# A change to a kernel

A Trainium2 kernel in raw Bass. Each change is traced through the code before it is run; then its result is given, and at the end why.

## The inputs

From the reference program:

~~~python
D_MODEL = 1024
BATCH = 1
SEQ = 256
DEPTH = 1
DEC_BATCH = 8
DEC_SEQ = 1
PAST_LEN = 2048
PAGE_SIZE = 128
D_CONV = D_MODEL
CONV_W = 3
N_RET_HEADS = 4
RET_DK = D_MODEL // N_RET_HEADS
RET_DV = 2 * RET_DK
RET_QK = N_RET_HEADS * RET_DK
RET_VDIM = N_RET_HEADS * RET_DV
RET_CHUNK = 128
ROPE_BASE = 10000.0
N_EXPERTS = 32
TOP_K = 4
D_FF = D_MODEL
SWIGLU_ALPHA = 1.702
SWIGLU_LIMIT = 7.0
EXPERT_BLOCK = 128
NORM_EPS = 1e-5
SPLIT_WIDTHS = (D_CONV, D_CONV, D_CONV, RET_QK, RET_QK, RET_VDIM, RET_VDIM, D_MODEL, D_MODEL)
N_IN_COLS = sum(SPLIT_WIDTHS)
kernel_name = "hybrid_conv_retention_moe_step"
_drawn_inputs = setup_inputs
def setup_inputs(seed: int = 0) -> dict:
    key = jax.random.key(seed)
    ks = jax.random.split(key, 20)
    f32 = jnp.float32
    nrm = lambda k, s, sc: jax.random.normal(k, s, f32) * sc
    return {
        "x_prompt": nrm(ks[0], (BATCH, SEQ, D_MODEL), 1.0),
        "x_sample": nrm(ks[1], (DEC_BATCH, DEC_SEQ, D_MODEL), 1.0),
        "state_conv": nrm(ks[2], (DEPTH, DEC_BATCH, CONV_W - 1, D_CONV), 0.5),
        "state_ret": nrm(ks[3], (DEPTH, DEC_BATCH, N_RET_HEADS, RET_DK, RET_DV), 0.1),
        "norm1": 1.0 + nrm(ks[4], (DEPTH, D_MODEL), 0.02),
        "w_in": nrm(ks[5], (DEPTH, D_MODEL, N_IN_COLS), D_MODEL ** -0.5),
        "conv_w": nrm(ks[6], (DEPTH, CONV_W, D_CONV), CONV_W ** -0.5),
        "w_a": nrm(ks[7], (DEPTH, D_CONV, D_MODEL), D_CONV ** -0.5),
        "w_b": nrm(ks[8], (DEPTH, RET_VDIM, D_MODEL), RET_VDIM ** -0.5),
        "w_o": nrm(ks[9], (DEPTH, D_MODEL, D_MODEL), D_MODEL ** -0.5),
        "norm2": 1.0 + nrm(ks[10], (DEPTH, D_MODEL), 0.02),
        "w_router": nrm(ks[11], (DEPTH, D_MODEL, N_EXPERTS), D_MODEL ** -0.5),
        "b_router": nrm(ks[12], (DEPTH, N_EXPERTS), 0.01),
        "w_e1": nrm(ks[13], (DEPTH, N_EXPERTS, D_MODEL, 2 * D_FF), D_MODEL ** -0.5),
        "b_e1": nrm(ks[14], (DEPTH, N_EXPERTS, 2 * D_FF), 0.02),
        "w_e2": nrm(ks[15], (DEPTH, N_EXPERTS, D_FF, D_MODEL), D_FF ** -0.5),
        "b_e2": nrm(ks[16], (DEPTH, N_EXPERTS, D_MODEL), 0.02),
        "norm_f": 1.0 + nrm(ks[17], (D_MODEL,), 0.02),
    }
def setup_inputs(seed=0):
    import zlib
    import numpy as np
    out = dict(_drawn_inputs(seed))
    spreads = {}
    factors = {'b_router': 2.813, 'b_e1': 5.501, 'b_e2': 6.277, 'norm_f': 2.87}
    for name, (base, spread) in spreads.items():
        noise = np.random.default_rng([zlib.crc32(name.encode()), seed]).standard_normal(out[name].shape)
        drawn = base * np.exp(spread * noise) if base else spread * noise
        out[name] = __import__('jax').numpy.asarray(drawn.astype(out[name].dtype))
    for name, factor in factors.items():
        out[name] = (out[name] * factor).astype(out[name].dtype)
    return out
~~~

## The kernel

This version passes the check below. Parts that the changes do not touch are left out, as marked.

~~~python
import concourse.bass as bass
from concourse import mybir
from contextlib import ExitStack
import numpy as np
F32 = mybir.dt.float32
BF16 = mybir.dt.bfloat16
I32 = mybir.dt.int32
ALU = mybir.AluOpType
ACT = mybir.ActivationFunctionType
AX = mybir.AxisListType
D = 1024
LP = 256
NS = 8
T = LP + NS
TT = 3
ROWS = (128, 128, NS)
KD = D // 128
H = 4
DK = D // H
DV = 2 * DK
NV = DV // 128
PAST = 2048
E = 32
TOP = 4
SLOTS = 64
PAIRS = E // 2
MAX_ROUNDS = -(-T // SLOTS)
ALPHA = 1.702
LIMIT = 7.0
EPS = 1e-5
PRIMED = 1
ADDS = 5
ADD_BANKS = (3, 6, 7, 4, 2)
TURN_BANKS = (5, 3)
Y_BANKS = (4, 2)
ADD_TILES = ((0, 0), (0, 1), (1, 0), (1, 1))
TILE_ORDER = (2, 0, 1)
EARLY = 128 + NS
TURNED_AT = (0, EARLY, 128)
SPLITS = ((0, 2, 0, D), (0, 0, 0, D), (1, 2, 0, D), (1, 0, 0, D),
          (0, 1, 0, D // 2), (0, 1, D // 2, D), (1, 1, 0, D // 2), (1, 1, D // 2, D))
RANKED = 4096.0
NO_LOGIT = 3.0e38
RING = 12
CH = 2048
MIXER_CHUNKS = 5 * RING
W1_CHUNKS = 4
W2_CHUNKS = W1_CHUNKS // 2
W1_KS, W2_FS = KD // W1_CHUNKS, KD // W2_CHUNKS
PAIR_CHUNKS = 2 * (W1_CHUNKS + W2_CHUNKS)
WIDE = W1_KS * 2 * D
SLOT_CHUNKS = WIDE // CH
RING_SLOTS = RING // SLOT_CHUNKS
WIDE_SLOTS = RING_SLOTS + 2
FIRST_ORDER = (0, 1, 2, 3, 6, 4, 5, 7, 8, 9, 10, 11)
SECOND_ORDER = (0, 1, 2, 3, 4, 5, 6, 7, 10, 11, 8, 9)
FIRST_HALVES = (5, 7)
COUNTED = PAIR_CHUNKS - 4
QUARTERS = 4
QUARTER_BANKS = (2, 0, 1, 2)
EPS_SUM, LAST_SUM, REST_SUM = 3, 4, 5
SQUARES = 6
SPARE_PAIRS = 2
SPARE_PARTS = 5
RAW_PARTS = 4
SUMS_BEHIND = 5
RAW_KS = KD // RAW_PARTS
WARMING = 10
WHOLE_CHUNKS = PAIR_CHUNKS - 2
SCRATCH = 2048
ARENA = 21672
OPENED = 7 * 512
C_ID = 0
C_KDEC = C_ID + 128
C_SLOT = C_KDEC + 2 * H
C_THR = C_SLOT + SLOTS
C_PICK = C_THR + MAX_ROUNDS
C_COS = C_PICK + E + 2
C_SIN, C_COSK, C_SINK = C_COS + T, C_COS + 2 * T, C_COS + 3 * T
C_MASK = C_COS + 4 * T
N_CONST = C_MASK + H * LP
TABLE_PARTS = (0, C_COS, C_MASK, N_CONST)
W_CB, W_CC, W_CH, W_Q, W_K, W_V, W_G, W_GA, W_GB = (0, 1024, 2048, 3072, 4096, 5120, 7168, 9216, 10240)
R_STATE, R_CONV, R_NORM, R_NORM2, N_PAR = 0, 2 * NS, 2 * NS + 3, 2 * NS + 4, 2 * NS + 5
def gamma(h):
    return 1.0 - 2.0 ** (-5 - h)
def shape_constants():
# ... lines 88 to 90 left out
    inv = f(10000.0) ** (-np.linspace(0.0, 1.0, 128, dtype=f))
    ang = (pos[None, :] * inv[:, None]).astype(f)
    c[:, C_COS:C_COS + T] = np.cos(ang)
    c[:, C_SIN:C_SIN + T] = np.sin(ang)
# ... lines 95 to 98 left out
    for h in range(H):
        d = q[None, :] - p[:, None]
        c[:, C_MASK + h * LP:C_MASK + (h + 1) * LP] = np.where(d >= 0, gamma(h) ** np.maximum(d, 0), 0.0)
        for t in range(2):
# ... lines 103 to 109 left out
def rows_before():
    p = np.arange(128)
    return (p[:, None] < p[None, :]).astype(np.float32)
def mixer_parts():
    def columns(name, row, c, last):
        return [(name, row + 512 * half, c, last) for half in range(2)]
    for g in range(2):
        yield from columns("w_in", 0, W_Q + 512 * g, ("proj", ("q", g), 3))
# ... lines 118 to 130 left out
    for g in range(2):
        for half in range(2):
            yield from columns("w_b", D * half, 512 * g, ("proj", ("wb", g), 3))
    for g in range(2):
        yield from columns("w_o", 0, 512 * g, ("wo", 1, g))
def ring_position(pair, n):
    if pair < SPARE_PAIRS:
        return None if n >= WHOLE_CHUNKS else WHOLE_CHUNKS * pair + n
    return PAIR_CHUNKS * pair - 2 * SPARE_PAIRS + n
def is_wide(pair):
    return SPARE_PAIRS <= pair < PAIRS - 2
def slot_of(pair, n):
    return ring_position(pair, n) % WIDE_SLOTS
def round_of_fillings():
    count, nth = [0] * WIDE_SLOTS, {}
    for pair in range(PAIRS):
        for n in range(PAIR_CHUNKS):
            if ring_position(pair, n) is not None and (n % 2 == 0 or not is_wide(pair)):
                at = slot_of(pair, n)
                count[at] += 1
                nth[pair, n] = count[at]
    return nth, count
FILLING, ROUND_FILLINGS = round_of_fillings()
LOOP_FILLINGS = 2 * PAIR_CHUNKS // WIDE_SLOTS
assert all(FILLING[pair + 2, n] == FILLING[pair, n] + LOOP_FILLINGS
           for pair in range(SPARE_PAIRS, PAIRS - 3) for n in range(0, PAIR_CHUNKS, 2))
def laid_out_mixer(inputs):
    parts = [inputs[name][0, row:row + 512, c:c + 512].reshape(4, 128, 512).transpose(1, 0, 2)
             for name, row, c, _ in mixer_parts()]
    return np.ascontiguousarray(np.stack(parts)).reshape(MIXER_CHUNKS, 128, CH)
def laid_out_experts(inputs):
    w1 = np.asarray(inputs["w_e1"][0]).reshape(PAIRS, W1_CHUNKS, 2 * W1_KS, 128, 2 * D).transpose(0, 1, 3, 2, 4)
    w2 = np.asarray(inputs["w_e2"][0]).reshape(PAIRS, W2_CHUNKS, 2 * W2_FS, 128, D).transpose(0, 1, 3, 2, 4)
    out = np.empty((PAIRS, PAIR_CHUNKS // 2, 128, 2 * WIDE), np.float32)
    out[:, :W1_CHUNKS].reshape(w1.shape)[...] = w1
    out[:, W1_CHUNKS:].reshape(w2.shape)[...] = w2
    by_columns = w2[-1, -1].reshape(128, KD, 2, QUARTERS, 128).transpose(0, 3, 1, 2, 4)
    out[-1, -1].reshape(by_columns.shape)[...] = by_columns
    return out
def along_partitions(rows):
    return np.ascontiguousarray(rows.T.reshape(KD, 128, len(rows)).transpose(1, 0, 2))
def laid_out_rows(inputs):
    return along_partitions(np.concatenate((inputs["state_conv"][0].reshape(2 * NS, D), inputs["conv_w"][0],
                                            inputs["norm1"], inputs["norm2"])))
def laid_out_tail(inputs):
    p = np.arange(128)
    same_row = (p[:, None] % 32 == p[None, :] % 32).astype(np.float32)
    return np.concatenate([same_row, np.repeat(inputs["norm_f"].reshape(4, 256), 32, axis=0)], axis=1)
PROJ_BANKS = 3
RS_BANK, TURN_BANK, SUM_BANK = 3, 4, 5
FIRST_BANKS = (3, 4, 6, 7)
DEFERRED = (3,)
LATE = (0, 1, 2)
INSIDE = 2
LATE_WORDS = 2 * (INSIDE * DV + len(LATE) * DK)
LATE_PAIR = 3
LATE_BASE = 16
STEP_EVERY = 5.0
SUMMED = 4
VALUES_TO_STEP = 14.0
CONV_ORDER = (("cc", 0), ("ch", 0), ("cc", 1), ("cb", 0), ("ch", 1))
def mixer_order():
    main = []
    def proj(name, work=3.6):
        main.extend([(("proj", name, j), work) for j in range(4)])
# ... lines 196 to 248 left out
    at = {e: i for i, e in enumerate(order)}
# ... lines 250 to 255 left out
    count, plan = [0] * 8, {}
    def use(name, bank):
        count[bank] += 1
        plan[name] = (bank, count[bank])
# ... lines 260 to 296 left out
def build(nc, a, o):
# ... lines 298 to 300 left out
    with ctx:
        def sb(name, shape, dt=F32):
            return ctx.enter_context(nc.sbuf_tensor(name, shape, dt))
        def sem(name):
            return ctx.enter_context(nc.semaphore(name))
        ring = sb("ring", [128, RING, CH])
# ... lines 307 to 321 left out
        def view(at, *dims):
            n = int(np.prod(dims))
            assert at + n <= ARENA
            v = arena[:, at:at + n]
            if len(dims) == 2:
                v = v.rearrange("p (a b) -> p a b", a=dims[0])
            if len(dims) == 3:
                v = v.rearrange("p (a b c) -> p a b c", a=dims[0], b=dims[1])
            return v
# ... lines 331 to 353 left out
        S = [view(17480 + 1024 * n, 2, DV) for n in range(3)]
        vb = [view(20552 + 512 * n, DV) for n in range(2)]
        cc = view(8704, 4, T)
        U = view(9760, 4, T + 2)
# ... lines 358 to 380 left out
        P = view(2048, TT * 2 * SLOTS // 2).bitcast(BF16).rearrange("p (t s) -> p t s", s=SLOTS)
# ... lines 382 to 411 left out
        psum = [ctx.enter_context(nc.psum_tensor(f"bank{n}", [128, 512], F32)) for n in range(8)]
# ... lines 413 to 416 left out
        def mask(h, n):
            return cst[:, C_MASK + h * LP:C_MASK + h * LP + n]
        v_kept_dram = nc.dram_tensor("v_kept", (H, 128, 2, DV), F32, kind="Internal").ap()
        k_kept_dram = nc.dram_tensor("k_kept", (H, 128, 2, DK), F32, kind="Internal").ap()
        late_dram = nc.dram_tensor("late", (128, LATE_WORDS), F32, kind="Internal").ap()
        def v_dram_of(h):
            return late_dram[:, 2 * DV * h:2 * DV * (h + 1)].rearrange("p (t v) -> p t v", t=2) if h < INSIDE else v_kept_dram[h]
        def k_dram_of(h):
            at = 2 * INSIDE * DV + 2 * DK * h
            return late_dram[:, at:at + 2 * DK].rearrange("p (t k) -> p t k", t=2) if h in LATE else k_kept_dram[h]
        v_dram = nc.dram_tensor("v_decode", (H, NS, DV), F32, kind="Internal").ap()
        chunk = [sem(f"chunk{n}") for n in range(RING)]
        slot_in = [chunk[SLOT_CHUNKS * n] for n in range(RING_SLOTS)] + [sem("rT_slot_in"), sem("merged_slot_in")]
# ... lines 430 to 461 left out
        late_in, late_done, late_read, late_out = raw_in
# ... lines 463 to 472 left out
        half_used = sem("half_used")
# ... lines 474 to 487 left out
        def fill(pe, name):
            bank, n = plan[name]
            if n > 1:
                pe.wait_ge(emptied[bank], n - 1)
            return psum[bank]
        def fills(ins, name):
            ins.then_inc(filled[plan[name][0]], 1)
        def read(eng, name):
            bank, n = plan[name]
            eng.wait_ge(filled[bank], n)
            return psum[bank]
        def empties(ins, name):
            ins.then_inc(emptied[plan[name][0]], 1)
        def was_read(eng, name):
            bank, n = plan[name]
            eng.wait_ge(emptied[bank], n)
        def was_filled(eng, name):
            bank, n = plan[name]
            eng.wait_ge(filled[bank], n)
# ... lines 507 to 510 left out
        def quarter_is_done(eng, r, it, q):
            if q % 2 == 0:
                eng.wait_ge(quarter_done, 2 * r + q // 2 + 1)
            elif q == 1:
                eng.wait_ge(chunk_used, COUNTED * it + COUNTED)
            else:
                eng.wait_ge(down_done, 2 * it + 2)
        def bank_of_quarter(t, q):
            return psum[((6, 7), (4, 5))[t][q % 2]][:, 0:256]
        def bank_of_logits(t):
            return "last_logits" if t == 1 else "logits"
        w_mixer, w_pairs = a["w_mixer"], a["w_pairs"]
        @block.sync
        def _(sp):
            def load_tables(n):
                c = slice(TABLE_PARTS[n], TABLE_PARTS[n + 1])
                sp.dma_start(cst[:, c], a["tables"][:, c]).then_inc(cst_in[n], 16)
            mixer = [last for *_, last in mixer_parts()]
            assert len(mixer) == MIXER_CHUNKS
            def slot_free(n):
                was_filled(sp, mixer[n])
            def load_first(k):
                n, c = k // 4, slice(512 * (k % 4), 512 * (k % 4 + 1))
                sp.dma_start(ring[:, n, c], w_mixer[n][:, c]).then_inc(first_w[k], 16)
            sp.dma_start(par[:, :, :], a["rows"]).then_inc(par_in, 16)
# ... lines 536 to 559 left out
                    else:
                        sp.wait_ge(chunk_used, COUNTED * it + (2 * (W1_CHUNKS - 1) + (W2_CHUNKS - 1) * e + part + 1))
            def load_spare(pair, parts):
                src = w_pairs[pair, PAIR_CHUNKS // 2 - 1][:, WIDE:2 * WIDE]
                for part in parts:
                    if part < len(spare):
                        dst, c = spare[part], slice(D * part, D * (part + 1))
                    else:
                        at = D * len(spare) + 512 * (part - len(spare))
                        dst, c = (spare_low, spare_high)[part - len(spare)], slice(at, at + 512)
                    sp.dma_start(dst, src[:, c]).then_inc(spare_in, 16)
            def load_opened(pair):
                src = w_pairs[pair, WHOLE_CHUNKS // 2][:, 0:WIDE]
                sp.dma_start(opened[:, :], src[:, 0:OPENED]).then_inc(opened_in, 16)
                sp.dma_start(short[:, :], src[:, OPENED:WIDE]).then_inc(opened_in, 16)
            def load_pair(it, pair, number, fresh=False, r=None):
                def is_free(n):
                    position = ring_position(number, n)
                    if n >= WIDE_SLOTS:
                        used(it, n - WIDE_SLOTS)
                    elif number == 0:
                        if not fresh:
                            return
                        if n < RING_SLOTS:
                            for part in range(SLOT_CHUNKS):
                                slot_free(MIXER_CHUNKS - RING + SLOT_CHUNKS * n + part)
                        elif n == RING_SLOTS:
                            was_filled(sp, ("proj", ("wb", 1), 3))
                        else:
                            was_filled(sp, ("wo", 1, 1))
                            was_filled(sp, "logits")
                            was_filled(sp, "last_logits")
                    else:
                        before = position - WIDE_SLOTS - ring_position(number - 1, 0)
                        used(it - 1, before)
                for n in FIRST_ORDER if number == 0 else SECOND_ORDER if number == 1 else range(PAIR_CHUNKS):
                    src = w_pairs[bass.ds(pair, 1), n // 2].rearrange("o p n -> p (o n)")
                    mine = src[:, WIDE * (n % 2):WIDE * (n % 2 + 1)]
                    if ring_position(number, n) is None:
                        if number > 0:
                            used(it - 1, n)
                        if number > 0 or not fresh:
                            if n == WHOLE_CHUNKS:
                                if number == 0:
                                    sp.wait_ge(late_out, 16 * len(LATE) * r + LATE_BASE)
                                load_opened(number)
                            else:
                                load_spare(number, range(SPARE_PARTS))
                        continue
                    at = slot_of(number, n)
                    dst = slots[at]
                    if number == PAIRS - 1 and n >= PAIR_CHUNKS - 2 * W2_CHUNKS:
                        is_free(n)
                        mine_in = piece[n - (PAIR_CHUNKS - 2 * W2_CHUNKS)]
                        for f in range(W2_FS):
                            sp.dma_start(dst[:, D * f:D * (f + 1)], mine[:, D * f:D * (f + 1)])\
                                .then_inc(mine_in[f] if f < W2_FS - 1 else slot_in[at], 16)
                    elif not is_wide(number):
                        if number == 0 and fresh and n == WIDE_SLOTS:
                            sp.wait_ge(xn2_ready, 4)
                            load_spare(0, (2,))
                        if number == 0 and fresh and n in FIRST_HALVES:
                            for half in range(2):
                                if n == RING_SLOTS - 1 and half == 0:
                                    sp.wait_ge(half_used, 1)
                                elif n == RING_SLOTS - 1 or half == 0:
                                    was_filled(sp, ("wo", 1, 1))
                                else:
                                    is_free(n)
                                cols = slice(WIDE // 2 * half, WIDE // 2 * (half + 1))
                                sp.dma_start(dst[:, cols], mine[:, cols]).then_inc(slot_in[at], 16)
                            continue
                        is_free(n)
                        sp.dma_start(dst, mine).then_inc(slot_in[at], 16)
                        if number == 0 and fresh and n == 4:
                            was_filled(sp, ("hT", 2, 0))
                            sp.wait_ge(xn2_ready, 1)
                            sp.wait_ge(hs_ready, 4)
                            load_spare(0, (0,))
                    elif n % 2 == 0:
                        is_free(n + 1)
                        sp.dma_start(wide_slots[at // 2], src).then_inc(slot_in[at], 16)
            def load_tail(r):
                sp.wait_ge(late_done, 2 * len(LATE) * (r + 1) + LATE_BASE)
                sp.dma_start(tail, a["tail"]).then_inc(tail_in, 16)
                sp.dma_start(nfb, a["norm_f"].rearrange("(o n) -> o n", o=1).to_broadcast([128, D])).then_inc(tail_in, 16)
            def load_late(r):
                used(r * PAIRS + SPARE_PAIRS - 1, WHOLE_CHUNKS)
                sp.dma_start(opened[:, 0:LATE_WORDS], late_dram).then_inc(late_in, 16)
                used(r * PAIRS + SPARE_PAIRS - 1, PAIR_CHUNKS - 1)
                sp.dma_start(late_v[INSIDE], v_kept_dram[LATE[INSIDE]]).then_inc(late_in, 16)
            def store_late(r):
                sp.wait_ge(late_read, 2 * len(LATE) * (r + 1) + LATE_BASE)
                for i, h in enumerate(LATE):
                    sp.dma_start(o["ret_prompt"][0, 0, h].rearrange("(k p) v -> p k v", p=128), late_st[i]).then_inc(late_out, 16)
            def load_rest(r):
                for pair in range(1, 4):
                    load_pair(r * PAIRS + pair, pair, pair)
                    if pair == LATE_PAIR - 1:
                        load_late(r)
                with sp.Fori(2, PAIRS // 2 - 1) as two:
                    load_pair(r * PAIRS + two * 2, two * 2, 4)
                    load_pair(r * PAIRS + two * 2 + 1, two * 2 + 1, 5)
                load_tail(r)
                for pair in range(PAIRS - 2, PAIRS):
                    load_pair(r * PAIRS + pair, pair, pair)
                store_late(r)
            was_filled(sp, ("rsT", H - 1))
            sp.wait_ge(router_ready, 1)
            load_opened(0)
            sp.wait_ge(prepared, 1)
            load_spare(0, (1, 3, 4))
            load_pair(0, 0, 0, fresh=True)
            load_rest(0)
            sp.wait_ge(rounds_ready, 1)
            rounds = sp.value_load(rounds_i[0:1, 0:1], min_val=1, max_val=MAX_ROUNDS)
            with sp.If(rounds > 1):
                with sp.Fori(1, rounds) as r:
                    sp.wait_ge(down_done, 2 * PAIRS * r)
                    load_pair(r * PAIRS, 0, 0, r=r)
                    load_rest(r)
            sp.wait_ge(kept_read, 2 * len(DEFERRED))
            sp.dma_start(o["ret_prompt"][0, 0, DEFERRED[0]].rearrange("(k p) v -> p k v", p=128), st_kept[0]).then_inc(kept_out, 16)
            for t in range(2):
                sp.wait_ge(y_scaled, t + 1)
                if t == 0:
                    sp.wait_ge(y_last, 1)
                    sp.dma_start(o["y_prompt"][0, 0:128, :], hx[:, 0, :]).then_inc(y_out, 16)
                else:
                    sp.dma_start(y_by_quarter[:, :, 2:4, :], by_quarter[:, 1, :, 2:4, :]).then_inc(y_out, 16)
            sp.wait_ge(hs_out, 1)
            sp.wait_ge(late_out, 16 * len(LATE) * rounds + LATE_BASE)
            for j in range(2):
                sp.dma_start(o["y_sample"][:, 0, 256 * j:256 * (j + 1)], hs[32 * j:32 * j + NS, :]).then_inc(y_out, 16)
            sp.wait_ge(y_out, 16 * 7)
            sp.wait_ge(kept_out, 16 * len(DEFERRED))
        @block.gpsimd
        def _(pool):
# ... lines 698 to 708 left out
            def load(n):
                h, b = divmod(n, NS)
                if n >= 3:
                    pool.wait_ge(S_out[n % 3], 16 * (n // 3))
                    pool.wait_ge(S_read, n - 2)
                pool.dma_start(S[n % 3], src[b, h].rearrange("(k p) v -> p k v", p=128)).then_inc(S_in[n % 3], 16)
            def load_v(n):
                h, b = divmod(n, NS)
                if b == 0:
                    pool.wait_ge(vs_out[h % 2], 64 * (h // 2 + 1))
                if n >= 2:
                    pool.wait_ge(S_new, n - 1)
                pool.dma_start(vb[n % 2], v_dram[h, b:b + 1, :].to_broadcast([128, DV])).then_inc(vb_in[n % 2], 16)
# ... lines 722 to 738 left out
            for n in range(3):
                pool.wait_ge(S_out[n], 16 * len(range(n, total, 3)))
            pool.dma_start(hx[0:NS, 2, :], a["x_sample"][:, 0, :]).then_inc(x_in[2], 16)
            was_filled(pool, ("rs", H - 1))
# ... lines 743 to 760 left out
            def rest(i):
                part, t, lo, hi = SPLITS[i]
                n = ROWS[t]
                pool.wait_ge(part_ready, i + 1)
                is_part = xp[:, t, part, lo:hi] if t < 2 else sample_part[0:n, part, :]
                if part == 0:
                    src, dst = xn2[t][0:n, lo:hi], xn2[t][0:n, lo:hi]
                else:
                    src, dst = xn2[t][0:n, lo:hi], xp[:, t, 2, lo:hi] if t < 2 else sample_part[0:n, 2, :]
                    pool.wait_ge(rest_ready, SPLITS.index((0, t, lo, hi)) + 1)
                pool.tensor_tensor(dst, src, is_part, ALU.subtract).then_inc(rest_ready, 1)
            for i in range(4):
                rest(i)
# ... lines 774 to 801 left out
        def _(ac):
# ... lines 803 to 913 left out
            def norm2(t):
                n = ROWS[t]
                ac.activation(squares2[t][0:n, :], hx[0:n, t, :], ACT.Square, accum_out=stat[0:n, t:t + 1]).then_inc(sumsq2, 1)
                ac.wait_ge(mean2, TILE_ORDER.index(t) + 1)
                ac.activation(stat[:, 6 + t:7 + t], stat[:, 3 + t:4 + t], ACT.Sqrt).then_inc(root2, 1)
            def split(part, t, lo=0, hi=D):
                n = ROWS[t]
                if part == 0:
                    ac.wait_ge(xn2_ready, TILE_ORDER.index(t) + 1 + (1 if lo else 0))
                else:
                    ac.wait_ge(rest_ready, SPLITS.index((0, t, lo, hi)) + 1)
                dst = xp[:, t, part, lo:hi] if t < 2 else sample_part[0:n, part, :]
                ac.activation(dst, xn2[t][0:n, lo:hi], ACT.Copy).then_inc(part_ready, 1)
            use = ("wo", 2, 0)
            bank = read(ac, use)
# ... lines 929 to 956 left out
            def low_half(g):
                ac.wait_ge(gathered, 2 * g + (1 + PRIMED))
                ac.activation(xgT[:, 0:4, :], psum[6][:, :].rearrange("p (k s) -> p k s", k=4), ACT.Copy).then_inc(xg_lo, 1)
            def state_half(i, g):
                ac.activation(st_kept[i][:, g, :], read(ac, ("st", DEFERRED[i], g))[:, :], ACT.Copy).then_inc(kept_read, 1)
# ... lines 962 to 966 left out
            split(1, 1, D // 2, D)
            ac.wait_ge(rest_ready, len(SPLITS))
            state_half(0, 0)
            state_half(0, 1)
            ac.wait_ge(rounds_ready, 1)
            rounds = ac.value_load(rounds_i[0:1, 0:1], min_val=1, max_val=MAX_ROUNDS)
            def square(t, q):
                dst = unused_squares[2 * q + t] if q < 2 else squares3[:, 2 * (q - 2) + t, :]
                at = LAST_SUM if q == QUARTERS - 1 else q
                ac.activation(dst.rearrange("p (c n) -> p c n", c=2), by_quarter[:, t, :, q, :],
                              ACT.Square, scale=D ** -0.5, accum_out=sums3[:, t, at:at + 1]).then_inc(quarter_squared, 1)
            with ac.Fori(0, rounds) as r:
                def late_state(i):
                    for g in range(2):
                        ac.wait_ge(late_done, 2 * len(LATE) * r + (2 * i + g + 1 + LATE_BASE))
                        ac.activation(late_st[i][:, g, :], psum[g][:, :], ACT.Copy).then_inc(late_read, 1)
                def expert_pair(pair, last=False, late=False):
                    it = r * PAIRS + pair
                    ac.wait_ge(pg_turned, it + (1 + PRIMED))
# ... lines 986 to 1046 left out
        def _(v):
# ... lines 1048 to 1051 left out
            def own(ins):
                steps[0] += 1
                ins.then_inc(dve, 1)
            def settle():
                v.wait_ge(dve, steps[0])
            def prepare_experts():
# ... lines 1058 to 1074 left out
                v.sem_inc(prepared, 1)
            def mean_to(src, dst, out_sem):
                v.tensor_scalar(dst, src, 1.0 / D, EPS, ALU.mult, ALU.add).then_inc(out_sem, 1)
            v.wait_ge(const_set, 7)
            own(v.memset(stat[:, 15:16], EPS))
            own(v.memset(sums3[:, :, EPS_SUM:EPS_SUM + 1], EPS))
            v.wait_ge(par_in, 16)
            for k in range(KD):
                if k % RAW_KS == 0:
                    v.wait_ge(raw_in[k // RAW_KS], 16)
                v.tensor_scalar(x_gained[:, k, :], x_raw[:, k, :], par[:, k, R_NORM:R_NORM + 1], None, ALU.mult).then_inc(xg_ready, 1)
            v.wait_ge(x_squared, 2)
            own(v.tensor_tensor(x_squares[:, 0:2, :], x_squares[:, 0:2, :], x_squares[:, 2:4, :], ALU.add))
# ... lines 1088 to 1100 left out
            def normalize():
                v.wait_ge(xg_ready, KD)
                v.tensor_tensor(xnT[:, :, :], x_gained[:, :, :], rinv.rearrange("p (o t) -> p o t", o=1).to_broadcast([128, KD, T]),
                                ALU.mult).then_inc(xn_ready, 1)
                v.wait_ge(xn_ready, 1)
                v.tensor_copy(xsT[:, :, 0:NS], xnT[:, :, LP:T]).then_inc(xsT_ready, 1)
            def rotate(event):
# ... lines 1108 to 1113 left out
                def times(i, x, table):
                    if (name, g) == ("k", 0):
                        return v.scalar_tensor_tensor(rot[:, i, :], x, DK ** -0.5, table, ALU.mult, ALU.mult)
                    return v.tensor_tensor(rot[:, i, :], x, table, ALU.mult)
# ... lines 1118 to 1123 left out
                was_read(v, hi)
                v.tensor_tensor(dst[:, j - 1, :], rot[:, 0, :], rot[:, 1, :], ALU.subtract).then_inc(qk_ready, 1)
                v.tensor_tensor(dst[:, j, :], rot[:, 2, :], rot[:, 3, :], ALU.add).then_inc(qk_ready, 1)
                qk[0] += 2
                v.wait_ge(qk_ready, qk[0])
# ... lines 1129 to 1194 left out
                    def tap(j, i):
                        return par[:, 4 * g + j, R_CONV + i:R_CONV + i + 1]
# ... lines 1197 to 1256 left out
            def turned(t, g):
                n = ROWS[t]
                use = ("hT", t, g)
                k = 4 if t < 2 else KD
                empties(v.tensor_copy(hT[:, 4 * g:4 * g + k, TURNED_AT[t]:TURNED_AT[t] + n],
                                      read(v, use)[:, 0:k * n].rearrange("p (k q) -> p k q", k=k)), use)
# ... lines 1263 to 1266 left out
            def wide(x):
                return x.to_broadcast([128, TT, E])
            def logits(t):
                n = ROWS[t]
                return v.scalar_tensor_tensor(L[0:n, t, :], psum[plan[bank_of_logits(t)][0]][0:n, E * t:E * (t + 1)],
                                              stat[0:n, 9 + t:10 + t], router_b[0:n, :], ALU.mult, ALU.add)
            def choose(tiles, some):
                own(v.memset(top8[:, some, TOP:8], NO_LOGIT))
                settle()
                for t in tiles:
                    own(v.match_replace(gt[:, t, :], top8[:, t, :], L[:, t, :], NO_LOGIT))
                settle()
                v.tensor_tensor(sel_b[:, some, :], gt[:, some, :], L[:, some, :], ALU.not_equal).then_inc(selected, 1)
            def first_pair(n, t):
                return rg[:, n, t, 0:2].rearrange("p (e o) -> p e o", o=1).to_broadcast([128, 2, SLOTS])
            def hot(dst, t):
                return v.tensor_tensor(dst, slot_no.rearrange("p (o s) -> p o s", o=1).to_broadcast([128, 2, SLOTS]),
                                       first_pair(0, t), ALU.is_equal)
            def scaled(t, lo, hi):
                n = ROWS[t]
                v.scalar_tensor_tensor(xn2[t][0:n, lo:hi], hx[0:n, t, lo:hi], stat[0:n, 9 + t:10 + t], n2b[0:n, lo:hi],
                                       ALU.mult, ALU.mult).then_inc(xn2_ready, 1)
# ... lines 1289 to 1362 left out
            def high_half(g):
                v.wait_ge(gathered, 2 * g + (2 + PRIMED))
                v.tensor_copy(xgT[:, 4:8, :], psum[7][:, :].rearrange("p (k s) -> p k s", k=4)).then_inc(xg_hi, 1)
# ... lines 1366 to 1389 left out
            def per_slot(n):
                return rgc[:, n, :, :].rearrange("p t (e o) -> p (t e) o", o=1).to_broadcast([128, 2 * TT, SLOTS])
            def one_hots(g, it):
                v.wait_ge(cols_ready, g)
                v.wait_ge(gathered, 2 * g + PRIMED)
                v.tensor_tensor(P, slots, per_slot(0), ALU.is_equal).then_inc(P_ready, 1)
                v.wait_ge(P_ready, 2 * g + (1 + PRIMED))
                v.wait_ge(pg_turned, it + PRIMED)
                v.tensor_tensor(Pg, P, per_slot(1), ALU.mult).then_inc(P_ready, 1)
            def add_results(n):
                v.wait_ge(combined, ADDS * n + 1)
                v.tensor_tensor(hs[:, :], hs[:, :], psum[ADD_BANKS[0]][:, 0:256], ALU.add).then_inc(added, 1)
                for i, (t, c) in enumerate(ADD_TILES):
                    v.wait_ge(combined, ADDS * n + (i + 2))
                    v.tensor_tensor(hx[:, t, 512 * c:512 * (c + 1)], hx[:, t, 512 * c:512 * (c + 1)],
                                    psum[ADD_BANKS[i + 1]][:, :], ALU.add).then_inc(added, 1)
                v.wait_ge(added, ADDS * n + 2 * ADDS)
            def activate(it, e):
                v.wait_ge(up_done, 2 * it + (e + 1))
                v.tensor_scalar(gcl, psum[2 * e][:, :], LIMIT, None, ALU.min).then_inc(g_clip, 1)
                if e == 1:
                    v.wait_ge(act_turned, 2 * it + 1)
                v.tensor_scalar(ucl, psum[2 * e + 1][:, :], LIMIT, -LIMIT, ALU.min, ALU.max).then_inc(u_clip, 1)
                v.wait_ge(g_clip, 2 * it + e + 1)
                v.wait_ge(u_clip, 2 * it + e + 1)
                v.scalar_tensor_tensor(ucl, ucl, 1.0, gcl, ALU.add, ALU.mult).then_inc(ug_ready, 1)
                v.wait_ge(ug_ready, 2 * it + e + 1)
                v.wait_ge(sig_ready, 2 * it + e + 1)
                v.tensor_tensor(acts, ucl, sig, ALU.mult).then_inc(act_ready, 1)
            def expert_pair(r, pair, first=False, last=False):
                it = r * PAIRS + pair
                if not first:
                    add_results(it - 1)
                activate(it, 0)
                one_hots(it + 1, it + 1)
                activate(it, 1)
                high_half(it + 1)
                for e in range(1 if last else 2):
                    v.wait_ge(down_done, 2 * it + e + 1)
                    v.tensor_copy(ysb[SLOTS * e:SLOTS * (e + 1), 0:512], psum[Y_BANKS[e]][0:64, :]).then_inc(y_ready, 1)
            def add_quarter(r, it, q):
                for t in range(2):
                    if q < 2:
                        v.wait_ge(quarter_combined, 4 * r + 2 * q + t + 1)
                    else:
                        v.wait_ge(combined, ADDS * it + (1 if q == 2 else 4) + t)
                    v.tensor_tensor(by_quarter[:, t, :, q, :], by_quarter[:, t, :, q, :],
                                    bank_of_quarter(t, q).rearrange("p (c n) -> p c n", c=2),
                                    ALU.add).then_inc(quarter_added if q < 2 else added, 1)
# ... lines 1439 to 1470 left out
        def _(pe):
# ... lines 1472 to 1474 left out
            def chunk_ready(n):
                pe.wait_ge(chunk[n % RING], 16 * (n // RING + 1))
            def weight(n, k):
                return ring[:, n % RING, 512 * k:512 * (k + 1)]
            first = {}
            def chunks_of(name, groups=1):
                if name not in first:
                    first[name] = at[0]
                    at[0] += 2 * groups
                return first[name]
            def project(event):
                _, name, j = event
                rhs, groups = {"wa": (aT, 1), "wb": (rT, 2)}.get(name[0], (x_gained if name == ("k", 0) else xnT, 1))
                n = chunks_of(name, groups)
                bank = fill(pe, event)
                for k in range(KD * groups):
                    if j == 0 and k % 4 == 0:
                        chunk_ready(n + k // 4)
                    ins = pe.matmul(bank[:, 0:T], weight(n + k // 4, k % 4)[:, 128 * j:128 * (j + 1)], rhs[:, k, :],
                                    start=k == 0, stop=k == KD * groups - 1)
                fills(ins, event)
# ... lines 1496 to 1616 left out
            def out_product(t, c, ks=range(KD)):
                bank = fill(pe, ("wo", t, c)) if ks[0] == 0 else psum[plan["wo", t, c][0]]
                for k in ks:
                    ins = pe.matmul(bank[:, :], merged[:, k, 128 * t:128 * (t + 1)], weight(n + 2 * c + k // 4, k % 4),
                                    start=k == 0, stop=k == KD - 1)
                if ks[-1] == KD - 1:
                    fills(ins, ("wo", t, c))
                return ins
            def turn(t, g):
                rows = ROWS[t]
                if t == 2:
                    pe.wait_ge(h_decode, 1)
                else:
                    was_read(pe, ("wo", t, g))
                bank = fill(pe, ("hT", t, g))
                for i in range(4 if t < 2 else KD):
                    k = 4 * g + i
                    ins = pe.transpose(bank[:, rows * i:rows * (i + 1)], hx[0:rows, t, 128 * k:128 * (k + 1)],
                                       ident[0:rows, 0:rows])
                fills(ins, ("hT", t, g))
            def route_logits(t, ks=range(KD)):
                if t == 1 and ks[0] == 0:
                    fill(pe, "last_logits")
                rows = ROWS[t]
                for g in range(2 if t < 2 else 1):
                    if 4 * g in ks:
                        was_read(pe, ("hT", t, g))
                for k in ks:
                    ins = pe.matmul(psum[plan[bank_of_logits(t)][0]][0:rows, E * t:E * (t + 1)], hT[:, k, TURNED_AT[t]:TURNED_AT[t] + rows],
                                    router[:, k, :], start=k == 0, stop=k == KD - 1)
                return ins
            def early_logits():
                for t, g in ((2, 0), (0, 0), (0, 1)):
                    was_read(pe, ("hT", t, g))
                bank = fill(pe, "early_logits")
                for k in range(KD):
                    j = k % 4
                    ins = pe.matmul(bank[32 * j:32 * (j + 1), 0:EARLY], router[:, k, :], hT[:, k, 0:EARLY], start=k < 4, stop=k >= 4)
                fills(ins, "early_logits")
            def logits_of_rows():
                was_read(pe, "early_logits")
                bank = fill(pe, "logits")
                for t in (0, 2):
                    ins = pe.matmul(bank[0:ROWS[t], E * t:E * (t + 1)], early[:, TURNED_AT[t]:TURNED_AT[t] + ROWS[t]],
                                    cst[:, C_PICK:C_PICK + E], start=True, stop=True)
                fills(ins, "logits")
            def final_states(first, last):
                pe.wait_ge(kept_in, 32 * len(DEFERRED))
                for step in range(first, last):
                    i, g, t = step // 4, step // 2 % 2, step % 2
                    use = ("st", DEFERRED[i], g)
                    bank = fill(pe, use) if t == 0 else psum[plan[use][0]]
                    ins = pe.matmul(bank[:, :], k_kept[i][:, t, 128 * g:128 * (g + 1)], v_kept[i][:, t, :],
                                    start=t == 0, stop=t == 1)
                    if t == 1:
                        fills(ins, use)
# ... lines 1673 to 1682 left out
            for t, g in ((2, 0), (0, 0), (0, 1), (1, 0)):
                turn(t, g)
            out_product(1, 1, range(0, 4)).then_inc(half_used, 1)
            pe.wait_ge(router_ready, 1)
            early_logits()
# ... lines 1688 to 1691 left out
            def rank(bank, t, tiles):
                for i in tiles:
                    ins = pe.matmul(bank[0:ROWS[t], E * t:E * (t + 1)], (tri_b if i == t else ones_b)[0:ROWS[i], 0:ROWS[t]],
                                    sel_b[0:ROWS[i], i, :], start=i == tiles[0], stop=i == tiles[-1])
                return ins
            def first_gather(half, tile):
                for k in range(4 * half, 4 * half + 4):
                    out, c = psum[6 + half][:, 128 * (k % 4):128 * (k % 4 + 1)], slice(128 * k, 128 * (k + 1))
                    if tile == 0:
                        for part in range(3):
                            pe.matmul(out, xp[:, 0, part, c], P[:, 0:2, :], start=part == 0 and k == 4 * half, stop=False)
                    elif tile == 1:
                        pe.matmul(out, xn2[1][:, c], P32, start=False, stop=False)
                    else:
                        ins = pe.matmul(out, xps[:, c], P[:, 4:6, :], start=False, stop=k % 4 == 3)
                if tile == 2:
                    ins.then_inc(gathered, 1)
# ... lines 1709 to 1753 left out
            def combine(n):
                pe.wait_ge(y_ready, 2 * n + 2)
                pe.wait_ge(y_hi_ready, 2 * n + 2)
                for j in range(4):
                    ins = pe.matmul(psum[ADD_BANKS[0]][32 * j:32 * (j + 1), 0:256], pgT[:, LP:LP + 32],
                                    ysb[:, 256 * j:256 * (j + 1)], start=True, stop=True)
                ins.then_inc(combined, 1)
                for i, (t, c) in enumerate(ADD_TILES):
                    pe.matmul(psum[ADD_BANKS[i + 1]][:, :], pgT[:, 128 * t:128 * (t + 1)], ysb[:, 512 * c:512 * (c + 1)],
                              start=True, stop=True).then_inc(combined, 1)
            def late_state(r, i):
                if i == 0:
                    pe.wait_ge(late_in, 32 * (r + 1) + LATE_BASE)
                else:
                    pe.wait_ge(late_read, 2 * len(LATE) * r + 2 * i + LATE_BASE)
                for g in range(2):
                    for t in range(2):
                        ins = pe.matmul(psum[g][:, :], late_k[i][:, t, 128 * g:128 * (g + 1)], late_v[i][:, t, :], start=t == 0, stop=t == 1)
                    ins.then_inc(late_done, 1)
            def expert_pair(r, pair, number, loops=0, late=False):
                it = r * PAIRS + pair
                g = it
                first, last = number == 0, number == PAIRS - 1
                def slot_ready(n):
                    if ring_position(number, n) is None:
                        if n == WHOLE_CHUNKS:
                            pe.wait_ge(opened_in, 32 * (SPARE_PAIRS * r + number + 1))
                        else:
                            pe.wait_ge(spare_in, 16 * SPARE_PARTS * (SPARE_PAIRS * r + number + 1))
                    elif (number, n) in FILLING:
                        at = slot_of(number, n)
                        pe.wait_ge(slot_in[at], 16 * (ROUND_FILLINGS[at] * r + loops * LOOP_FILLINGS + FILLING[number, n])
                                   + 16 * slot_base[at])
                def held(n, at):
                    if ring_position(number, n) is None:
                        if n == WHOLE_CHUNKS:
                            return opened[:, at:at + 512] if at < OPENED else short[:, :]
                        if at < D * len(spare):
                            return spare[at // D][:, at % D:at % D + 512]
                        return spare_high if at % D else spare_low
                    return slots[slot_of(number, n)][:, at:at + 512]
                def first_layer(e, ks):
                    for k in ks:
                        if e == 0 and k in (0, 4):
                            pe.wait_ge(xg_hi if k else xg_lo, g + (1 + PRIMED))
                        n = W1_CHUNKS * e + k // W1_KS
                        if k >= 0 and k % W1_KS == 0:
                            slot_ready(n)
                        for q in range(2):
                            for side in range(2):
                                out = psum[2 * e + q][64 * side:64 * (side + 1), :]
                                c = D * q + 512 * side
                                if k < 0:
                                    pe.matmul(out, pick[:, e, :], bp[:, c:c + 512], start=True, stop=False)
                                else:
                                    ins = pe.matmul(out, xgT[:, k, 64 * e:64 * (e + 1)],
                                                    held(n, 2 * D * (k % W1_KS) + c), start=False, stop=k == KD - 1)
                        if k >= 0 and k % W1_KS == W1_KS - 1:
                            ins.then_inc(up_done if k == KD - 1 else chunk_used, 1)
                pe.wait_ge(pick_ready, g + 1)
                if first:
                    first_layer(0, range(-1, KD))
                    pe.wait_ge(added, ADDS * it + ADDS)
                    final_states(2, 4)
                else:
                    before = W1_KS if last else 6
                    first_layer(0, range(-1, before))
                    pe.wait_ge(xg_hi, g + (1 + PRIMED))
                    combine(it - 1)
                    first_layer(0, range(before, KD))
                pe.wait_ge(P_ready, 2 * g + (2 + PRIMED))
                for t, n in enumerate(ROWS):
                    ins = pe.transpose(psum[TURN_BANKS[0]][:, 128 * t:128 * t + n],
                                       Pg[0:n, 2 * t:2 * t + 2, :].rearrange("p e s -> p (e s)"), ident[0:n, 0:n])
                ins.then_inc(pg_turned, 1)
                if first:
                    pe.wait_ge(kept_read, 2 * len(DEFERRED))
                    pe.wait_ge(rest_ready, len(SPLITS))
                pe.wait_ge(added, ADDS * it + ADDS)
                def turn_acts(e):
                    pe.wait_ge(act_ready, 2 * it + e + 1)
                    for k in range(4):
                        ins = pe.transpose(psum[TURN_BANKS[e]][:, 128 * k:128 * (k + 1)], acts[:, 128 * k:128 * (k + 1)], ident)
                    ins.then_inc(act_turned, 1)
                def second_layer(e, fs):
                    if fs[0] == 0:
                        for side in range(2):
                            ins = pe.matmul(psum[Y_BANKS[e]][64 * side:64 * (side + 1), :], pick[:, e, :],
                                            bp2[:, 512 * side:512 * (side + 1)], start=True, stop=False)
                        if e == 1:
                            ins.then_inc(pick_read, 1)
                        pe.wait_ge(actT_ready, 2 * it + (e + 1))
                    for f in fs:
# ... lines 1847 to 1855 left out
                        for side in range(2):
                            ins = pe.matmul(psum[Y_BANKS[e]][64 * side:64 * (side + 1), :], lhs,
                                            held(n, D * (f % W2_FS) + 512 * side), start=False, stop=f == KD - 1)
                        if f % W2_FS == W2_FS - 1:
                            ins.then_inc(down_done if f == KD - 1 else chunk_used, 1)
                def last_columns():
                    for q in range(QUARTERS):
                        n = PAIR_CHUNKS - W2_CHUNKS + q // 2
                        for side in range(2):
                            ins = pe.matmul(psum[QUARTER_BANKS[q]][64 * side:64 * (side + 1), 128 * q:128 * (q + 1)], pick[:, 1, :],
                                            bp2[:, 512 * side + 128 * q:512 * side + 128 * (q + 1)], start=True, stop=False)
                        if q == 0:
                            pe.wait_ge(actT_ready, 2 * it + 2)
# ... lines 1869 to 1925 left out
                else:
                    second_layer(1, range(0, 4))
                    if late:
                        pe.wait_ge(late_read, 2 * len(LATE) * (r + 1) + LATE_BASE)
                    second_layer(1, range(4, KD))
            with pe.Fori(0, rounds) as r:
# ... lines 1932 to 1941 left out
            pe.wait_ge(tail_in, 32 * rounds)
            pe.matmul(psum[3][:, 0:1], same_row, stat[:, 4:5], start=True, stop=True).then_inc(hs_summed, 1)
INPUTS = ["x_prompt", "x_sample", "state_conv", "state_ret", "norm2",
          "w_router", "b_router", "b_e1", "b_e2", "norm_f"]
OUTPUTS = [("y_prompt", (1, LP, D)), ("y_sample", (NS, 1, D)), ("conv_prompt", (1, 1, 2, D)),
           ("ret_prompt", (1, 1, H, DK, DV)), ("conv_sample", (1, NS, 2, D)), ("ret_sample", (1, NS, H, DK, DV))]
def kernel(**inputs):
# ... lines 1949 to 1959 left out
    a = {n: nc.dram_tensor(f"in_{n}", x.shape, F32, kind="ExternalInput").ap() for n, x in arrays.items()}
    o = {n: nc.dram_tensor(f"out_{n}", s, F32, kind="ExternalOutput").ap() for n, s in OUTPUTS}
# ... lines 1962 to 1965 left out
~~~

## The check

Each version is built for the chip and then run in the instruction-level simulator with its race detector on. The run must end, and the outputs must be finite and agree with the reference within bounds. A version can fail by a data race, a semaphore race, a deadlock, NaN or inf, wrong values, a read of memory that it has not written, or a refusal by the build. The simulator fills memory that was never written with NaN and refuses most reads of bytes that still belong to an earlier tile.

## Change 1, to the kernel above

~~~diff
--- before.py
+++ after.py
@@ -55,6 +55,7 @@
 FIRST_ORDER = (0, 1, 2, 3, 6, 4, 5, 7, 8, 9, 10, 11)
 SECOND_ORDER = (0, 1, 2, 3, 4, 5, 6, 7, 10, 11, 8, 9)
 FIRST_HALVES = (5, 7)
+BY_HALVES = (0, WIDE_SLOTS)
 COUNTED = PAIR_CHUNKS - 4
 QUARTERS = 4
 QUARTER_BANKS = (2, 0, 1, 2)
@@ -147,7 +148,7 @@
         for n in range(PAIR_CHUNKS):
             if ring_position(pair, n) is not None and (n % 2 == 0 or not is_wide(pair)):
                 at = slot_of(pair, n)
-                count[at] += 1
+                count[at] += 2 if (pair, n) == BY_HALVES else 1
                 nth[pair, n] = count[at]
     return nth, count
 FILLING, ROUND_FILLINGS = round_of_fillings()
@@ -572,7 +573,7 @@
                 src = w_pairs[pair, WHOLE_CHUNKS // 2][:, 0:WIDE]
                 sp.dma_start(opened[:, :], src[:, 0:OPENED]).then_inc(opened_in, 16)
                 sp.dma_start(short[:, :], src[:, OPENED:WIDE]).then_inc(opened_in, 16)
-            def load_pair(it, pair, number, fresh=False, r=None):
+            def load_pair(it, pair, number, fresh=False, round_no=None):
                 def is_free(n):
                     position = ring_position(number, n)
                     if n >= WIDE_SLOTS:
@@ -601,7 +602,7 @@
                         if number > 0 or not fresh:
                             if n == WHOLE_CHUNKS:
                                 if number == 0:
-                                    sp.wait_ge(late_out, 16 * len(LATE) * r + LATE_BASE)
+                                    sp.wait_ge(late_out, 16 * len(LATE) * round_no + LATE_BASE)
                                 load_opened(number)
                             else:
                                 load_spare(number, range(SPARE_PARTS))
@@ -618,6 +619,15 @@
                         if number == 0 and fresh and n == WIDE_SLOTS:
                             sp.wait_ge(xn2_ready, 4)
                             load_spare(0, (2,))
+                        if (number, n) == BY_HALVES:
+                            for half in range(2):
+                                if half == 0:
+                                    sp.wait_ge(half_used, round_no + 2)
+                                else:
+                                    is_free(n)
+                                cols = slice(WIDE // 2 * half, WIDE // 2 * (half + 1))
+                                sp.dma_start(dst[:, cols], mine[:, cols]).then_inc(slot_in[at], 16)
+                            continue
                         if number == 0 and fresh and n in FIRST_HALVES:
                             for half in range(2):
                                 if n == RING_SLOTS - 1 and half == 0:
@@ -669,14 +679,14 @@
             load_opened(0)
             sp.wait_ge(prepared, 1)
             load_spare(0, (1, 3, 4))
-            load_pair(0, 0, 0, fresh=True)
+            load_pair(0, 0, 0, fresh=True, round_no=0)
             load_rest(0)
             sp.wait_ge(rounds_ready, 1)
             rounds = sp.value_load(rounds_i[0:1, 0:1], min_val=1, max_val=MAX_ROUNDS)
             with sp.If(rounds > 1):
                 with sp.Fori(1, rounds) as r:
                     sp.wait_ge(down_done, 2 * PAIRS * r)
-                    load_pair(r * PAIRS, 0, 0, r=r)
+                    load_pair(r * PAIRS, 0, 0, round_no=r)
                     load_rest(r)
             sp.wait_ge(kept_read, 2 * len(DEFERRED))
             sp.dma_start(o["ret_prompt"][0, 0, DEFERRED[0]].rearrange("(k p) v -> p k v", p=128), st_kept[0]).then_inc(kept_out, 16)
@@ -1808,6 +1818,8 @@
                                 else:
                                     ins = pe.matmul(out, xgT[:, k, 64 * e:64 * (e + 1)],
                                                     held(n, 2 * D * (k % W1_KS) + c), start=False, stop=k == KD - 1)
+                        if first and e == 0 and k == 0:
+                            ins.then_inc(half_used, 1)
                         if k >= 0 and k % W1_KS == W1_KS - 1:
                             ins.then_inc(up_done if k == KD - 1 else chunk_used, 1)
                 pe.wait_ge(pick_ready, g + 1)
~~~

### Trace

1. The hunks, in order.
 - `BY_HALVES = (0, WIDE_SLOTS)`: a new constant.
 - `round_of_fillings`: `count[at]` rises by 2 for that (pair, n). This alters `FILLING`, `ROUND_FILLINGS` and the waits on `slot_in`.
 - `load_pair`: parameter `r` becomes `round_no`, also inside the `late_out` wait.
 - `load_pair`: a new branch loads (0, 8) by two DMAs. It waits on `half_used`, then calls `is_free`, and each DMA adds 16 to `slot_in[at]`.
 - The two calls for pair 0 pass `round_no=0` and `round_no=r`.
 - `first_layer` on PE: `half_used` rises by 1 on the last matmul of k == 0, e == 0, in pair 0.

2. Constants. `W1_CHUNKS` is 4 and `W2_CHUNKS` 2. `W1_KS` is 8//4 = 2 and `W2_FS` 8//2 = 4. `PAIR_CHUNKS` is 12, `WIDE` is 2·2·1024 = 4096 words, `SLOT_CHUNKS` is 2, `RING_SLOTS` 6, `WIDE_SLOTS` 8 and `WHOLE_CHUNKS` 10. So `BY_HALVES` is (0, 8), `ring_position(0, 8)` is 8 and its slot is 0. Chunk 8 is the first of the second layer of e = 0. Slot 0 held chunk 0 before it, which is k = 0 and k = 1 of `first_layer(0, ...)`. `WIDE_SLOTS` is defined above the new line, so the name resolves.

3. Does the first half belong only to k = 0? The read is `held(n, 2 * D * (k % W1_KS) + c)` with c = 0, 512, 1024, 1536 and 512 columns each. For k = 0 that covers 0:2048, and for k = 1 it covers 2048:4096. The new DMA writes `cols = slice(WIDE // 2 * half, ...)`, which is 0:2048 then 2048:4096. While k = 1 is read, the first DMA touches disjoint bytes. The first layer of e = 1 reads chunks 4 to 7, never chunk 0.

4. Is the increment late enough to cover every read of k = 0? `ins` at that point is the matmul of q = 1, side = 1, the last of four. The Trainium skill, on TensorE, states that matmuls start and complete in program order and that an increment attached to an engine instruction fires on completion. Thus all four reads are done. At k = 0 the test `k % W1_KS == W1_KS - 1` is 0 == 1, so no second `then_inc` lands on the same instruction. At k = -1 the condition is false, so `ins` is never read before its assignment.

5. Values of `half_used`. `out_product(1, 1, range(0, 4)).then_inc(half_used, 1)` gives 1. In the round with number r, pair 0 adds one at k = 0: round 0 gives 2, round 1 gives 3, and with `MAX_ROUNDS` = ceil(264/64) = 5, round 4 gives 6. The wait is `round_no + 2`: 2, 3, ..., 6. Before round r's k = 0 the value is r + 1, one short, so an older increment cannot satisfy it. Only `number == 0` sets `first`, and the `e == 0` test keeps the second call of `first_layer` out. Lines 1932 to 1941, the loop body that calls `expert_pair`, are left out, and the change does not touch them.

6. Can the older wait `sp.wait_ge(half_used, 1)` at n = 5 be harmed? `FIRST_ORDER` puts chunk 0 before 5, so PE might have raised 2 by then. Both increments are by PE in order, so a value of 1 or 2 each implies that `out_product` has finished. Nothing printed clears the semaphore. That closes it.

7. Is the write of half 0 ordered after the earlier DMA into slot 0? PE passed `slot_ready(0)` before k = 0, which needs that DMA's full 16, and SP then waits on PE's increment. In round 0 the mixer's reads of the ring were released through `slot_free(48)` and `slot_free(49)` before chunk 0 was loaded. In later rounds chunk 0 follows `down_done` of the whole earlier round. Half 1 keeps `is_free(8)`, which is `used(it, 0)`: its tested value comes from `chunk_used`, raised at k = 1.

8. Counting of slot 0. In pair 0: n = 0 gives 1, and n = 8 gives 3. In pair 1, positions 10 to 19, slot 0 is position 16, n = 6, giving 4. Pair 2 starts at position 20, and its n = 4 at position 24 gives 5. PE waits on 16, 48, 64, 80 above the base. SP posts 16 for n = 0, 32 for the two halves, then 16 each. These agree. Other slots' counts do not change.

9. Can a partial sum meet a wait? The skill on DMA warns that two DMAs in flight sharing a semaphore may mix their increments. Here the two halves may overlap, but the only wait they serve needs 48, the total of all three DMAs, so both must have landed. The wait on 16 was passed before half 0 could be issued. The next filling of slot 0, (1, 6), runs `is_free`: `before` is 16 - 8 - 0 = 8, so it waits until PE has used chunk 8, hence until PE passed 48. No fourth DMA can fill in for a missing half.

10. Later rounds: `ROUND_FILLINGS[0]` is one larger. The new branch tests `(number, n) == BY_HALVES` without `fresh`, so each round issues both halves. `FIRST_HALVES` holds 5 and 7, only for `fresh`, and these concern slots 5 and 7; `slot_base` absorbs such extras in lines left out, and slot 0 gains nothing that is only fresh. The assertion compares pairs from 2 up with `LOOP_FILLINGS` = 3. The extra count sits in pair 0 and shifts both sides equally, so it holds. On PE the loop of pairs uses number 2 and 3 with `loops * LOOP_FILLINGS`, unaffected.

11. Does the branch get reached, with its neighbours intact? For number 0, `is_wide` is false and the `PAIRS - 1` branch is not taken. The fresh block at n == 8 with `xn2_ready` 4 and `load_spare(0, (2,))` stands before the new branch. `continue` skips the plain DMA, avoiding a third load. The skipped block below concerns n == 4 only.

12. Deadlock? SP now waits on k = 0 before it waits on k = 1. PE needs chunk 0, already issued, and `xg_lo` for k = 0. It needs nothing from chunk 8 before that. All waits for half 0 are implied by what `is_free(8)` already demanded, so SP issues no later than before. PE's wait at chunk 8 follows its own increments, so no cycle arises.

13. The rename. All of `load_pair` is printed, and its single use of `r` became `round_no`. Calls in `load_rest` omit it, with numbers 1 to 15, which reach neither `late_out` nor `BY_HALVES`. The fresh call passes 0, and `half_used` gets an integer 2; in the loop `r + 2` is a register expression of the same form as other waits. Two slices of an SBUF tensor with 128 partitions and 2048 contiguous words are legal for a DMA; source and destination use the same `cols`.

14. Weighing. The riskiest new access is the DMA into columns 0:2048 of slot 0 while PE works on k = 1. It is closed by `ins.then_inc(half_used, 1)` on the last matmul of k = 0 together with `sp.wait_ge(half_used, round_no + 2)`. The counting is closed by `count[at] += 2`. Left out are the body of `used`, `slot_base` and part of `second_layer`; nothing printed there conflicts. The forecast is that the version passes.

Verdict before the run: it passes the check (chance of passing: 93 in 100).

### Result

The version passed the check. It also gave the right result on a Trainium2 chip.

## Why change 1 passed

A near version failed with a data race:

~~~text
RaceCondition: Single-core race (core 0)
WRITE(ring) without proper synchronization with prior op READ(ring) which is PE instruction #1357, but this WRITE is only synchronized with PE instructions through #1356. The current op is SDMA packets on HWDGE queue of SP (qSPDynamicHW) engines 0,1,2,3,4,5,6,7,8,9,10,11,12,13,14,15 (#94 on engine 0).
Prior Instruction I-4921 :  PE Matmult wait:S[chunk4]>=R[PE_tmp_4918] out=[dt.float32@bank0_set:[[512, 64], [1, 512]]] in=[dt.float32@ring_set+8192:[[24576, 128], [1, 512]], dt.float32@arena_set+512:[[21672, 128], [1, 64]]] start_tensor_calc=False stop_tensor_calc=False tile_size=(128, 64) tile_position=(0, 0) 
[cut]
~~~

From that version to this one:

~~~diff
--- before.py
+++ after.py
@@ -56,5 +56,5 @@
 SECOND_ORDER = (0, 1, 2, 3, 4, 5, 6, 7, 10, 11, 8, 9)
 FIRST_HALVES = (5, 7)
-BY_HALVES = (1, 0)
+BY_HALVES = (0, WIDE_SLOTS)
 COUNTED = PAIR_CHUNKS - 4
 QUARTERS = 4
@@ -574,5 +574,5 @@
                 sp.dma_start(opened[:, :], src[:, 0:OPENED]).then_inc(opened_in, 16)
                 sp.dma_start(short[:, :], src[:, OPENED:WIDE]).then_inc(opened_in, 16)
-            def load_pair(it, pair, number, fresh=False, r=None, round_no=None):
+            def load_pair(it, pair, number, fresh=False, round_no=None):
                 def is_free(n):
                     position = ring_position(number, n)
@@ -603,5 +603,5 @@
                             if n == WHOLE_CHUNKS:
                                 if number == 0:
-                                    sp.wait_ge(late_out, 16 * len(LATE) * r + LATE_BASE)
+                                    sp.wait_ge(late_out, 16 * len(LATE) * round_no + LATE_BASE)
                                 load_opened(number)
                             else:
@@ -665,5 +665,5 @@
             def load_rest(r):
                 for pair in range(1, 4):
-                    load_pair(r * PAIRS + pair, pair, pair, round_no=r)
+                    load_pair(r * PAIRS + pair, pair, pair)
                     if pair == LATE_PAIR - 1:
                         load_late(r)
@@ -680,5 +680,5 @@
             sp.wait_ge(prepared, 1)
             load_spare(0, (1, 3, 4))
-            load_pair(0, 0, 0, fresh=True)
+            load_pair(0, 0, 0, fresh=True, round_no=0)
             load_rest(0)
             sp.wait_ge(rounds_ready, 1)
@@ -687,5 +687,5 @@
                 with sp.Fori(1, rounds) as r:
                     sp.wait_ge(down_done, 2 * PAIRS * r)
-                    load_pair(r * PAIRS, 0, 0, r=r)
+                    load_pair(r * PAIRS, 0, 0, round_no=r)
                     load_rest(r)
             sp.wait_ge(kept_read, 2 * len(DEFERRED))
~~~

The fragile access is the early DMA into columns 0:2048 of slot 0, made while PE still works on k = 1. `BY_HALVES = (0, WIDE_SLOTS)` names chunk 8 of pair 0. It reuses slot 0, whose first half is read only at k = 0 of e = 0. `if first and e == 0 and k == 0: ins.then_inc(half_used, 1)` fires after the last of those four matmuls, and `half_used, round_no + 2` cannot pass sooner. Half 1 keeps `is_free(n)`.

The near version had `BY_HALVES = (1, 0)`, and no differing line touches the PE increment. That chunk has ring position 10, so slot 2, whose first half is read at k = 4. The signal at k = 0 did not cover it. The message names the pair: the DMA write, and a Matmult at `ring_set+8192` (2 · 4096 words, slot 2) waiting on `chunk4`, which is `slot_in[2]`, writing bank 0. This is the first k = 4 matmul. Synchronisation through #1356 likely comes from the earlier wait for chunk 1, ending at k = 3.

The deciding rule is in the code: the signal must follow the last read of the bytes being replaced. The Trainium skill adds that matmuls complete in program order and that an attached increment fires on completion. The near version on a chip: not run.

The trace in hindsight. The forecast was right. Steps 3 to 5 decided it: they match half 0 of slot 0 to k = 0 and give waits 2 to 6 against `half_used` values that reach them only at that k. Steps 8 and 9 close the counts: 16, 48, 64, 80. Step 13 is false in "with numbers 1 to 15": `load_rest` passes only 1, 2, 3, 4, 5, 14 and 15; none is 0, so its conclusion stands. Half 1 and the next filling rest on the left-out `used`, and later rounds on the left-out `slot_base`, as step 14 says. The pass shows no fault from these on the tested input; it does not show how many rounds ran.

To carry over. When a chunk load is split so that one half starts early on a separate semaphore, derive the ring slot of that chunk, find which k last reads that half, and check that the increment sits after exactly that read in every round.
